# A change to a kernel

A Trainium2 kernel in raw Bass for eight cores. Each change is traced through the code before it is run; then its result is given, and at the end why.

## The inputs

From the reference program:

~~~python
D_MODEL = 1024
BATCH = 2
SEQ = 16384
DEPTH = 1
DEC_BATCH = 32
DEC_SEQ = 32
PAST_LEN = 2048
D_MIX = D_MODEL
W_A = D_MIX // 2
W_B = D_MIX - W_A
CONV_W = 3
HIST_C = CONV_W - 1
POOL_WINDOWS = (2, 4, 8, 16)
N_GROUPS_B = len(POOL_WINDOWS)
GC = W_B // N_GROUPS_B
HIST_P = max(POOL_WINDOWS) - 1
PLE_DIM = 256
PROJ_W = 4 * W_A + 2 * W_B
EPS = 1e-6
def setup_inputs(seed: int = 0) -> dict:
    key = jax.random.key(seed)
    ks = jax.random.split(key, 20)
    f32 = jnp.float32
    nrm = lambda k, shape, s: jax.random.normal(k, shape, f32) * s
    return {
        "x_prompt": nrm(ks[0], (BATCH, SEQ, D_MODEL), 1.0),
        "x_sample": nrm(ks[1], (DEC_BATCH, DEC_SEQ, D_MODEL), 1.0),
        "cache_conv": nrm(ks[2], (DEPTH, DEC_BATCH, HIST_C, W_A), 1.0),
        "cache_pool": nrm(ks[3], (DEPTH, DEC_BATCH, HIST_P, W_B), 1.0),
        "p_prompt": nrm(ks[4], (DEPTH, BATCH, SEQ, PLE_DIM), 1.0),
        "p_sample": nrm(ks[5], (DEPTH, DEC_BATCH, DEC_SEQ, PLE_DIM), 1.0),
        "g_mix": 1.0 + nrm(ks[6], (DEPTH, D_MODEL), 0.05),
        "w_in": nrm(ks[7], (DEPTH, D_MODEL, PROJ_W), D_MODEL ** -0.5),
        "conv_w": nrm(ks[8], (DEPTH, CONV_W, W_A), CONV_W ** -0.5),
        "conv_b": nrm(ks[9], (DEPTH, W_A), 0.02),
        "pool_w": nrm(ks[10], (DEPTH, N_GROUPS_B, GC, GC), GC ** -0.5),
        "pool_scale": 1.0 + nrm(ks[11], (DEPTH, W_B), 0.1),
        "w_out": nrm(ks[12], (DEPTH, D_MIX, D_MODEL), D_MIX ** -0.5),
        "g_ple": 1.0 + nrm(ks[13], (DEPTH, D_MODEL), 0.05),
        "w_ple_gate": nrm(ks[14], (DEPTH, D_MODEL, D_MODEL), D_MODEL ** -0.5),
        "w_ple": nrm(ks[15], (DEPTH, PLE_DIM, D_MODEL), PLE_DIM ** -0.5),
        "g_final": 1.0 + nrm(ks[16], (D_MODEL,), 0.05),
    }
~~~

## The kernel

This version passes the check below. Parts that the changes do not touch are left out, as marked.

~~~python
import numpy as np
from contextlib import ExitStack
import concourse.bass as bass
import concourse.mybir as mybir
from concourse.bass_utils import run_bass_kernel_spmd
F32 = mybir.dt.float32
BF16 = mybir.dt.bfloat16
AF = mybir.ActivationFunctionType
ALU = mybir.AluOpType
D = 1024
PW = 3072
PLE = 256
EPS = 1e-6
HALO = 16
NCORES = 8
def build(NPS):
    NT = NPS + 1
    NPTOK = NPS * 512
    NQ = 4 * NPS + 1
    NXB = 9
    nc = bass.Bass("TRN2", target_bir_lowering=False)
    def din(name, shape):
        return nc.dram_tensor(name, shape, F32, kind="ExternalInput").ap()
    def dout(name, shape):
        return nc.dram_tensor(name, shape, F32, kind="ExternalOutput").ap()
    xp = din("xp", [HALO + NPTOK, D])
    pp = din("pp", [NPTOK, PLE])
    xs = din("xs", [128, D])
    ps_in = din("ps", [128, PLE])
    cconvT = din("cconvT", [128, 4, 4, 2])
    cpoolT = din("cpoolT", [128, 4, 4, 15])
    w_in = din("w_in", [24, 128, D])
    w_out = din("w_out", [D, D])
    w_gate = din("w_gate", [D, D])
    w_ple = din("w_ple", [PLE, D])
    pool_w = din("pool_w", [4, 128, 128])
    prm_in = din("prm", [128, 36])
    gfin_in = din("gfin", [128, D])
    icnt_in = din("icnt", [128, 4, 16])
    ident_in = nc.dram_tensor("ident", [128, 128], BF16, kind="ExternalInput").ap()
    yp = dout("yp", [NPTOK, D])
    ys = dout("ys", [128, D])
    sconv_p = dout("sconv_p", [128, 4, 2])
    spool_p = dout("spool_p", [128, 4, 15])
    sconv_s = dout("sconv_s", [128, 4, 4, 2])
    spool_s = dout("spool_s", [128, 4, 4, 15])
    es = ExitStack()
    with es:
        def sb(name, shape, dt):
            return es.enter_context(nc.sbuf_tensor(name, shape, dt))
        def psum(name, shape, dt):
            return es.enter_context(nc.psum_tensor(name, shape, dt))
        def sem(name):
            return es.enter_context(nc.semaphore(name))
        xh = sb("xh", [128, NXB, D], F32)
        pin = sb("pin", [128, 4, PLE], F32)
        winb = sb("winb", [128, 8, PW], BF16)
        woutb = sb("woutb", [128, 8, D], BF16)
        wgb = sb("wgb", [128, 8, D], BF16)
        wpb = sb("wpb", [128, 2, D], BF16)
        pwb = sb("pwb", [128, 4, 128], BF16)
        prm = sb("prm_sb", [128, 36], F32)
        gfin = sb("gfin_sb", [128, D], F32)
        icnt = sb("icnt_sb", [128, 4, 16], F32)
        idb = sb("idb", [128, 128], BF16)
        nh = sb("nh", [128, 1], F32)
        hn = [sb(f"hn{i}", [128, D], BF16) for i in range(3)]
        pb = [sb(f"pb{i}", [128, PLE], BF16) for i in range(2)]
        hnT = [sb(f"hnT{i}", [128, 8, 512], BF16) for i in range(2)]
        hnTh = sb("hnTh", [128, 8, HALO], BF16)
        yT = [sb(f"yT{i}", [128, 8, 512], BF16) for i in range(2)]
        hn2T = [sb(f"hn2T{i}", [128, 8, 128], BF16) for i in range(2)]
        pT = [sb(f"pT{i}", [128, 2, 128], BF16) for i in range(3)]
        th = sb("th0", [128, D], F32)
        UP = [sb(f"UP{c}", [128, 1, 2 + 512], F32) for c in range(4)]
        VP = [sb(f"VP{g}", [128, 1, 16 + 512], F32) for g in range(4)]
        US = [UP[c][:, 0, 0:4 * 34].rearrange("p (s t) -> p s t", s=4) for c in range(4)]
        VS = [VP[g][:, 0, 0:4 * 48].rearrange("p (s t) -> p s t", s=4) for g in range(4)]
        tA2 = sb("tA2", [128, 512], F32)
        tA3 = sb("tA3", [128, 512], F32)
        tB1 = sb("tB1", [128, 512], F32)
        sA = sb("sA", [128, 16 + 512], F32)
        sB = sb("sB", [128, 16 + 512], F32)
        tB3 = sb("tB3", [128, 512], BF16)
        t16 = sb("t16", [128, 16], F32)
        t16h = sb("t16h", [128, 16], F32)
        st1 = sb("st1", [128, NQ], F32)
        st2 = sb("st2", [128, NQ], F32)
        st3 = sb("st3", [128, NQ], F32)
        sth = sb("sth", [128, 1], F32)
        TR = psum("TR", [128, 1024], BF16)
        NF, NTB = 4, 3
        FB = [psum(f"FB{i}", [128, 512], F32) for i in range(NF)]
        TB = [psum(f"TB{i}", [128, 512], F32) for i in range(NTB)]
        d_x = [sem(f"d_x{i}") for i in range(NXB)]
        d_p = [sem(f"d_p{i}") for i in range(4)]
        d_y = [sem(f"d_y{i}") for i in range(NXB)]
        d_stg = [sem(f"d_stg{i}") for i in range(4)]
        d_misc, d_halo, d_cache = sem("d_misc"), sem("d_halo"), sem("d_cache")
        d_statep, d_states = sem("d_statep"), sem("d_states")
        pe_a, pe_b, pe_m = sem("pe_projA"), sem("pe_projB"), sem("pe_poolmm")
        pe_hA, pe_hB = sem("pe_haloA"), sem("pe_haloB")
        pe_th, pe_tn, pe_tp, pe_to = sem("pe_trhalo"), sem("pe_trN"), sem("pe_trP"), sem("pe_trO")
        pe_w, pe_g, pe_p = sem("pe_wout"), sem("pe_gate"), sem("pe_ple")
        a_hsq, a_hhn, a_hh, a_hv = sem("a_halosq"), sem("a_halohn"), sem("a_haloh"), sem("a_halov")
        a_u, a_z, a_c, a_v, a_zb = sem("a_u"), sem("a_siluA"), sem("a_conv0"), sem("a_v"), sem("a_siluB")
        a_sq1, a_hn1, a_sq2, a_hn2 = sem("a_sq1"), sem("a_hn1"), sem("a_sq2"), sem("a_hn2")
        a_sq3, a_pb, a_th = sem("a_sq3"), sem("a_pb"), sem("a_tanh")
        v_hst, v_hT, v_hu = sem("v_halost"), sem("v_haloT"), sem("v_halou")
        v_u, v_c1, v_c2, v_y = sem("v_u"), sem("v_conv1"), sem("v_conv2"), sem("v_bconv")
        v_s, v_t16, v_pl, v_m = sem("v_sum"), sem("v_t16"), sem("v_pooled"), sem("v_mixB")
        v_s1, v_s2, v_s3 = sem("v_st1"), sem("v_st2"), sem("v_st3")
        v_nT, v_pT, v_oT = sem("v_hnT"), sem("v_pT"), sem("v_hn2T")
        v_add, v_gp, v_fin = sem("v_add"), sem("v_gateple"), sem("v_fin")
        g_nh, g_hpw = sem("g_nh"), sem("g_halopow")
        g_ya, g_uh, g_vh, g_s = sem("g_ya"), sem("g_uhist"), sem("g_vhist"), sem("g_sum")
        g_p1, g_p2, g_p3, g_add = sem("g_pow1"), sem("g_pow2"), sem("g_pow3"), sem("g_add")
        s_stg = [sem(f"s_stg{i}") for i in range(4)]
        N_MISC = 4
        def nsub(i):
            return 4 if i < NPS else 1
        def ntok(i):
            return 512 if i < NPS else 128
        gmix_b = prm[:, 0:8].unsqueeze(2).to_broadcast([128, 8, 128])
        def cw(jj, c):
            col = 16 + jj * 4 + c
            return prm[:, col:col + 1]
        def cbias(c):
            return prm[:, 28 + c:29 + c]
        def pscale(g):
            return prm[:, 32 + g:33 + g]
# ... lines 132 to 138 left out
        for gi in range(8):
# ... lines 140 to 145 left out
        STG_USES = [len([s for s in range(len(stages)) if s % 4 == v]) for v in range(4)]
        def stage_src(w):
            kind, k = w
            if kind == "in":
                return w_in[k].rearrange("p (k n) -> p k n", k=8)
            if kind == "out":
                return w_out[k * 128:(k + 1) * 128, :]
            if kind == "gate":
                return w_gate[k * 128:(k + 1) * 128, :]
            if kind == "ple":
                return w_ple[k * 128:(k + 1) * 128, :]
            return pool_w.rearrange("g c d -> c g d")
        def stage_view(w):
            v = stg_views[stage_no[w] % 4]
            if w[0] == "in":
                return v.rearrange("p (k n) -> p k n", k=8)
            if w[0] == "pool":
                return v[:, 0:512].rearrange("p (g n) -> p g n", g=4)
            return v
        def wait_landed(e, w):
            s = stage_no[w]
            e.wait_ge(d_stg[s % 4], 16 * (s // 4 + 1))
        def wait_converted(e, w):
            s = stage_no[w]
            e.wait_ge(s_stg[s % 4], s // 4 + 1)
        def consumed(w):
            return s_stg[stage_no[w] % 4]
# ... lines 173 to 175 left out
        for i in range(NT):
            for gi in range(8):
                c = gi // 2
                if gi % 2 == 0:
# ... lines 180 to 183 left out
                    if gi > 0:
                        fb_uses += [(v_m, 4 * i + c)]
                else:
                    if i == 0:
                        fb_uses += [(a_hv, c + 1)]
# ... lines 189 to 197 left out
                    if 0 <= gi - 2 < 4:
                        s.append(("tr", 4 * (i - 1) + gi - 2))
                    if gi < 4:
                        s.append(("wout", 4 * (i - 1) + gi))
                steps.append(s)
            return steps
        N_TR = {1: 0, 5: 1, 6: 2, 7: 3}
        N_NORM = {0: 0, 4: 1, 5: 2, 6: 3}
        last_q = NQ - 1
        tb_uses = []
        tr_uses = [(v_hT, 1)] + [(v_nT, j + 1) for j in range(4)]
        for i in range(NT + 1):
            todo = o_steps(i) if i < NT else [[("wout", last_q), ("tr", last_q), ("gate", last_q)]]
            for gi, s in enumerate(todo):
                for what, q in s:
                    if what == "wout":
                        tb_uses += [(v_add, 2 * q + 1), (v_add, 2 * q + 2)]
                        tr_uses += [(v_pT, q + 1)]
                    elif what == "gate":
                        tb_uses += [(a_th, 2 * q + 1), (a_th, 2 * q + 2), (v_gp, 2 * q + 1), (v_gp, 2 * q + 2)]
                    else:
                        tr_uses += [(v_oT, q + 1)]
                if i + 1 < NT and gi in N_TR and N_TR[gi] < nsub(i + 1):
                    tr_uses += [(v_nT, 4 * (i + 1) + N_TR[gi] + 1)]
        hn_uses = [("halo", 0)] + [("N", j) for j in range(4)]
        for i in range(NT):
            for gi in range(8):
                if i >= 1 and gi < 4:
                    hn_uses.append(("O", 4 * (i - 1) + gi))
                if i + 1 < NT and gi in N_NORM and N_NORM[gi] < nsub(i + 1):
                    hn_uses.append(("N", 4 * (i + 1) + N_NORM[gi]))
        hn_uses.append(("O", last_q))
        hn_at = {u: n for n, u in enumerate(hn_uses)}
        def hn_buf(u):
            return hn[hn_at[u] % 3]
        def wait_hn_free(e, u):
            n = hn_at[u] - 3
            if n >= 0:
                kind, q = hn_uses[n]
                if kind == "halo":
                    e.wait_ge(pe_th, 1)
                elif kind == "N":
                    e.wait_ge(pe_tn, q + 1)
                else:
                    e.wait_ge(pe_to, q + 1)
        def U_of(i, c):
            return UP[c] if i < NPS else US[c]
        def V_of(i, g):
            return VP[g] if i < NPS else VS[g]
        def dims(i):
            return (1, 512) if i < NPS else (4, 32)
        def v3(ap, i):
            return ap.rearrange("p (s t) -> p s t", s=dims(i)[0])
        def sv(buf, i):
            S_, T_ = dims(i)
            return buf[:, 0:S_ * (16 + T_)].rearrange("p (s t) -> p s t", s=S_)
        def sums(i, g):
            S_, T_ = dims(i)
            V, a3, b3 = V_of(i, g), sv(sA, i), sv(sB, i)
            W = 2 ** (g + 1)
            lo = 16 - (W - 2)
            steps = [(a3[:, :, lo:16 + T_], V[:, :, lo:16 + T_], V[:, :, lo - 1:15 + T_])]
            src, dst, sh = a3, b3, 2
            while 2 * sh <= W:
                lo = 16 - (W - 2 * sh)
                steps.append((dst[:, :, lo:16 + T_], src[:, :, lo:16 + T_], src[:, :, lo - sh:16 + T_ - sh]))
                src, dst, sh = dst, src, 2 * sh
            return steps, src
        fb_bank = {}
        n = 0
        for i in range(NT):
            for gi in range(8):
                c = gi // 2
                names = []
                if gi % 2 == 0:
# ... lines 273 to 275 left out
                    if gi > 0:
                        names += [("M", i, c - 1, 0)]
                else:
                    if i == 0:
                        names += [("hB", c, 0)]
# ... lines 281 to 288 left out
        for i in range(NT + 1):
            for s in o_steps(i) if i < NT else [[("wout", last_q), ("gate", last_q)]]:
                for what, q in s:
                    for name in {"wout": ["wout"], "gate": ["gate", "ple"], "tr": []}[what]:
                        tb_bank[(name, q)] = (TB[n % NTB], TB[(n + 1) % NTB])
                        n += 2
        def tensor_program(e):
            pos = {"fb": 0, "tb": 0, "tr": 0}
            def take_fb():
                n = pos["fb"]
                pos["fb"] += 1
                if n >= NF:
                    e.wait_ge(*fb_uses[n - NF])
                return FB[n % NF]
            def take_tb():
                n = pos["tb"]
                pos["tb"] += 1
                if n >= NTB:
                    e.wait_ge(*tb_uses[n - NTB])
                return TB[n % NTB]
            def take_tr():
                n = pos["tr"]
                pos["tr"] += 1
                if n >= 1:
                    e.wait_ge(*tr_uses[n - 1])
            def proj(ch, src, n, done):
                bank = take_fb()
                for k in range(8):
                    mm = e.matmul(bank[:, 0:n], lhsT=winb[:, k, ch * 128:(ch + 1) * 128], rhs=src[:, k, 0:n],
                                  start=(k == 0), stop=(k == 7))
                mm.then_inc(done, 1)
            def transposes(src, nch, rows, done):
                take_tr()
                for k in range(nch):
                    t = e.transpose(out=TR[:, k * 128:k * 128 + rows], in_=src[0:rows, k * 128:(k + 1) * 128],
                                    identity=idb[0:rows, 0:rows])
                t.then_inc(done, 1)
            def n_transposes(i, j):
                q = 4 * i + j
                e.wait_ge(a_hn1, q + 1)
                transposes(hn_buf(("N", q)), 8, 128, pe_tn)
            def pool_mm(i, g):
                n = ntok(i)
                e.wait_ge(v_pl, 4 * i + g + 1)
                bank = take_fb()
                if i == 0 and g == 0:
                    wait_converted(e, ("pool", 0))
                e.matmul(bank[:, 0:n], lhsT=pwb[:, g, :], rhs=tB3[:, 0:n], start=True, stop=True).then_inc(pe_m, 1)
            def o_wout(q):
                i, j = q // 4, q % 4
                e.wait_ge(g_ya, 4 * i + 4)
                e.wait_ge(v_m, 4 * i + 4)
                if q == 0:
                    wait_converted(e, ("out", 4))
                    wait_converted(e, ("out", 5))
                    wait_converted(e, ("out", 6))
                    wait_converted(e, ("out", 7))
                b0 = take_tb()
                b1 = take_tb()
                for k in range(8):
                    for hf, b in ((0, b0), (1, b1)):
                        mm = e.matmul(b[:, :], lhsT=yT[i % 2][:, k, j * 128:(j + 1) * 128],
                                      rhs=woutb[:, k, hf * 512:(hf + 1) * 512], start=(k == 0), stop=(k == 7))
                        if k == 7:
                            mm.then_inc(pe_w, 1)
                e.wait_ge(a_pb, q + 1)
                transposes(pb[q % 2], 2, 128, pe_tp)
            def o_tr(q):
                e.wait_ge(a_hn2, q + 1)
                transposes(hn_buf(("O", q)), 8, 128, pe_to)
            def o_gate(q):
                e.wait_ge(v_oT, q + 1)
                if q == 0:
                    wait_converted(e, ("gate", 4))
                    wait_converted(e, ("gate", 5))
                    wait_converted(e, ("gate", 6))
                    wait_converted(e, ("gate", 7))
                    wait_converted(e, ("ple", 0))
                    wait_converted(e, ("ple", 1))
                b0 = take_tb()
                b1 = take_tb()
                for k in range(8):
                    for hf, b in ((0, b0), (1, b1)):
                        mm = e.matmul(b[:, :], lhsT=hn2T[q % 2][:, k, :], rhs=wgb[:, k, hf * 512:(hf + 1) * 512],
                                      start=(k == 0), stop=(k == 7))
                        if k == 7:
                            mm.then_inc(pe_g, 1)
                e.wait_ge(v_pT, q + 1)
                b0 = take_tb()
                b1 = take_tb()
                for k in range(2):
                    for hf, b in ((0, b0), (1, b1)):
                        mm = e.matmul(b[:, :], lhsT=pT[q % 3][:, k, :], rhs=wpb[:, k, hf * 512:(hf + 1) * 512],
                                      start=(k == 0), stop=(k == 1))
                        if k == 1:
                            mm.then_inc(pe_p, 1)
            e.wait_ge(d_misc, 16 * N_MISC)
            e.wait_ge(a_hhn, 1)
            transposes(hn_buf(("halo", 0)), 8, HALO, pe_th)
            for j in range(4):
                n_transposes(0, j)
            for i in range(NT):
                n = ntok(i)
                src = hnT[i % 2]
                steps = o_steps(i)
                e.wait_ge(v_nT, 4 * i + nsub(i))
                for gi in range(8):
                    c = gi // 2
                    if i == 0:
                        for cc in groups[gi]:
                            wait_converted(e, ("in", cc))
                    if gi % 2 == 0:
                        if i == 0:
                            proj(c, hnTh, HALO, pe_hA)
                            proj(8 + c, hnTh, HALO, pe_hA)
                        proj(c, src, n, pe_a)
                        proj(8 + c, src, n, pe_a)
                        proj(12 + c, src, n, pe_a)
                        proj(4 + c, src, n, pe_a)
                        if gi > 0:
                            pool_mm(i, c - 1)
                    else:
                        if i == 0:
                            proj(16 + c, hnTh, HALO, pe_hB)
                        proj(16 + c, src, n, pe_b)
                        proj(20 + c, src, n, pe_b)
                    for what, q in steps[gi]:
                        if what == "gate":
                            o_gate(q)
                        elif what == "tr":
                            o_tr(q)
                        else:
                            o_wout(q)
                    if i + 1 < NT and gi in N_TR and N_TR[gi] < nsub(i + 1):
                        n_transposes(i + 1, N_TR[gi])
                pool_mm(i, 3)
            o_wout(last_q)
            o_tr(last_q)
            o_gate(last_q)
        def scalar_program(e):
            def square1(q):
                e.wait_ge(d_x[q % NXB], 16 * (q // NXB + 1))
                wait_hn_free(e, ("N", q))
                e.activation(out=hn_buf(("N", q))[:, :], in_=xh[:, q % NXB, :], func=AF.Square,
                             accum_out=st1[:, q:q + 1]).then_inc(a_sq1, 1)
            def scale1(q):
                e.wait_ge(g_p1, q + 1)
                e.activation(out=hn_buf(("N", q))[:, :], in_=xh[:, q % NXB, :], func=AF.Copy,
                             scale=st1[:, q:q + 1]).then_inc(a_hn1, 1)
            def square2(q):
                e.wait_ge(v_add, 2 * q + 2)
                wait_hn_free(e, ("O", q))
                e.activation(out=hn_buf(("O", q))[:, :], in_=xh[:, q % NXB, :], func=AF.Square,
                             accum_out=st2[:, q:q + 1]).then_inc(a_sq2, 1)
            def scale2(q):
                e.wait_ge(g_p2, q + 1)
                e.activation(out=hn_buf(("O", q))[:, :], in_=xh[:, q % NXB, :], func=AF.Copy,
                             scale=st2[:, q:q + 1]).then_inc(a_hn2, 1)
            def square3(q):
                e.wait_ge(g_add, q + 1)
                e.activation(out=th[:, :], in_=xh[:, q % NXB, :], func=AF.Square,
                             accum_out=st3[:, q:q + 1]).then_inc(a_sq3, 1)
            def tanh(q):
                if q == 0:
                    e.wait_ge(s_stg[1], STG_USES[1])
                else:
                    e.wait_ge(a_sq3, q)
                for hf in range(2):
                    bank = tb_bank[("gate", q)][hf]
                    e.wait_ge(pe_g, 2 * q + hf + 1)
                    e.activation(out=th[:, hf * 512:(hf + 1) * 512], in_=bank[:, :], func=AF.Tanh,
                                 scale=0.5).then_inc(a_th, 1)
            def pcast(q):
                if q >= NQ:
                    return
                e.wait_ge(d_p[q % 4], 16 * (q // 4 + 1))
                if q >= 2:
                    e.wait_ge(pe_tp, q - 1)
                e.activation(out=pb[q % 2][:], in_=pin[:, q % 4, :], func=AF.Copy).then_inc(a_pb, 1)
            def u_copy(i, c):
                n, T_ = ntok(i), dims(i)[1]
                if 1 <= i < NPS:
                    e.wait_ge(g_uh, 4 * (i - 1) + c + 1)
                if i == NPS:
                    e.wait_ge(d_cache, 16 * 8)
                e.wait_ge(pe_a, 16 * i + 4 * c + 1)
                e.activation(out=U_of(i, c)[:, :, 2:2 + T_], in_=v3(fb_bank[("A", i, c, 0)][:, 0:n], i),
                             func=AF.Copy).then_inc(a_u, 1)
            def silu_conv(i, c):
                n, T_ = ntok(i), dims(i)[1]
                e.wait_ge(g_ya, 4 * i + c)
                e.wait_ge(pe_a, 16 * i + 4 * c + 3)
                e.activation(out=tA2[:, 0:n], in_=fb_bank[("A", i, c, 2)][:, 0:n], func=AF.Silu).then_inc(a_z, 1)
                e.wait_ge(v_u, 4 * i + c + 1)
                e.activation(out=v3(tA3[:, 0:n], i), in_=U_of(i, c)[:, :, 0:T_], func=AF.Identity, scale=cw(0, c),
                             bias=cbias(c)).then_inc(a_c, 1)
            def v_copy(i, g):
                n, T_ = ntok(i), dims(i)[1]
                if 1 <= i < NPS:
                    e.wait_ge(g_vh, 4 * (i - 1) + g + 1)
                e.wait_ge(pe_b, 8 * i + 2 * g + 1)
                e.activation(out=V_of(i, g)[:, :, 16:16 + T_], in_=v3(fb_bank[("B", i, g, 0)][:, 0:n], i),
                             func=AF.Copy).then_inc(a_v, 1)
            def silu_b(i, g):
                n = ntok(i)
                e.wait_ge(v_m, 4 * i + g)
                e.wait_ge(pe_b, 8 * i + 2 * g + 2)
                e.activation(out=tB1[:, 0:n], in_=fb_bank[("B", i, g, 1)][:, 0:n], func=AF.Silu).then_inc(a_zb, 1)
            def convert(w, out, **scaled):
                wait_landed(e, w)
                e.activation(out=out, in_=stage_view(w), func=AF.Copy, **scaled).then_inc(consumed(w), 1)
            e.wait_ge(d_misc, 16 * N_MISC)
            e.wait_ge(d_halo, 16)
            e.activation(out=hn_buf(("halo", 0))[0:HALO, :], in_=th[0:HALO, :], func=AF.Square,
                         accum_out=sth[0:HALO, :]).then_inc(a_hsq, 1)
            e.wait_ge(g_hpw, 1)
            e.activation(out=hn_buf(("halo", 0))[0:HALO, :], in_=th[0:HALO, :], func=AF.Copy,
                         scale=sth[0:HALO, :]).then_inc(a_hhn, 1)
            square1(0)
# ... lines 508 to 515 left out
            for i in range(NT):
                o = 4 * (i - 1)
                for gi in range(8):
# ... lines 519 to 521 left out
                    if gi % 2 == 0:
                        if i == 0:
# ... lines 524 to 526 left out
                            e.activation(out=t16h[:, 0:HALO], in_=fb_bank[("hA", c, 0)][:, 0:HALO],
                                         func=AF.Copy).then_inc(a_hh, 1)
                        u_copy(i, c)
                    else:
                        if i == 0:
                            e.wait_ge(pe_hB, c + 1)
                            e.activation(out=VP[c][:, 0, 0:16], in_=fb_bank[("hB", c, 0)][:, 0:HALO],
                                         func=AF.Copy).then_inc(a_hv, 1)
                        v_copy(i, c)
                    if i >= 1 and 1 <= gi <= 4:
# ... lines 537 to 541 left out
                    if gi % 2 == 0:
                        silu_conv(i, c)
                    else:
                        silu_b(i, c)
                    if i == 0:
# ... lines 547 to 552 left out
                        if gi == 6:
                            for k in range(2):
                                convert(("ple", k), wpb[:, k, :], scale=0.5)
                        if gi == 7:
                            pcast(0)
                    else:
                        if 3 <= gi <= 6:
                            tanh(o + gi - 3)
# ... lines 561 to 563 left out
                    if i + 1 < NT and gi in N_NORM and N_NORM[gi] < nsub(i + 1):
                        square1(4 * (i + 1) + N_NORM[gi])
            square2(last_q)
            scale2(last_q)
            tanh(last_q)
            square3(last_q)
        def vector_program(e):
            def stat(sem_in, val, col, done):
                e.wait_ge(sem_in, val)
                e.tensor_scalar(out=col, in0=col, scalar1=1.0 / D, scalar2=EPS, op0=ALU.mult,
                                op1=ALU.add).then_inc(done, 1)
            def stat1(q):
                stat(a_sq1, q + 1, st1[:, q:q + 1], v_s1)
            def stat2(q):
                stat(a_sq2, q + 1, st2[:, q:q + 1], v_s2)
            def stat3(q):
                stat(a_sq3, q + 1, st3[:, q:q + 1], v_s3)
            def copy_hnT(q):
                i, j = q // 4, q % 4
                e.wait_ge(pe_tn, q + 1)
                e.tensor_copy(out=hnT[i % 2][:, :, j * 128:(j + 1) * 128],
                              in_=TR[:, :].rearrange("p (k t) -> p k t", k=8)).then_inc(v_nT, 1)
            def copy_hn2T(q):
                e.wait_ge(pe_to, q + 1)
                e.tensor_copy(out=hn2T[q % 2][:], in_=TR[:, :].rearrange("p (k t) -> p k t", k=8)).then_inc(v_oT, 1)
            def copy_pT(q):
                e.wait_ge(pe_tp, q + 1)
                e.tensor_copy(out=pT[q % 3][:], in_=TR[:, 0:256].rearrange("p (k t) -> p k t", k=2)).then_inc(v_pT, 1)
            def add_out(q):
                for hf in range(2):
                    x = xh[:, q % NXB, hf * 512:(hf + 1) * 512]
                    e.wait_ge(pe_w, 2 * q + hf + 1)
                    e.tensor_tensor(out=x, in0=tb_bank[("wout", q)][hf][:, :], in1=x, op=ALU.add).then_inc(v_add, 1)
            def gate_ple(q):
                for hf in range(2):
                    t = th[:, hf * 512:(hf + 1) * 512]
                    e.wait_ge(a_th, 2 * q + hf + 1)
                    e.wait_ge(pe_p, 2 * q + hf + 1)
                    e.scalar_tensor_tensor(out=t, in0=t, scalar=1.0, in1=tb_bank[("ple", q)][hf][:, :], op0=ALU.add,
                                           op1=ALU.mult).then_inc(v_gp, 1)
            def final(q):
                x = xh[:, q % NXB, :]
                e.wait_ge(g_p3, q + 1)
                e.scalar_tensor_tensor(out=x, in0=x, scalar=st3[:, q:q + 1], in1=gfin[:], op0=ALU.mult,
                                       op1=ALU.mult).then_inc(v_fin, 1)
            def u_mul(i, c):
                n, T_ = ntok(i), dims(i)[1]
                U = U_of(i, c)
                e.wait_ge(a_u, 4 * i + c + 1)
                e.wait_ge(pe_a, 16 * i + 4 * c + 2)
                e.tensor_tensor(out=U[:, :, 2:2 + T_], in0=v3(fb_bank[("A", i, c, 1)][:, 0:n], i),
                                in1=U[:, :, 2:2 + T_], op=ALU.mult).then_inc(v_u, 1)
# ... lines 616 to 628 left out
            def window_sum(i, g):
                e.wait_ge(a_v, 4 * i + g + 1)
                for n, (out, in0, in1) in enumerate(sums(i, g)[0]):
                    if n > 0:
                        e.wait_ge(v_s, 3 * i + g + n)
                    e.tensor_tensor(out=out, in0=in0, in1=in1, op=ALU.add).then_inc(v_s, 1)
            def pooled(i, g):
                n, T_ = ntok(i), dims(i)[1]
                V, fin = V_of(i, g), sums(i, g)[1]
                W = 2 ** (g + 1)
                if g < 2:
                    e.wait_ge(v_s, 3 * i + (1 if g == 0 else 3))
                else:
                    e.wait_ge(g_s, 7 * i + (3 if g == 2 else 7))
                e.wait_ge(pe_m, 4 * i + g)
                p = e.scalar_tensor_tensor(out=v3(tB3[:, 0:n], i), in0=fin[:, :, 16:16 + T_], scalar=1.0 / W,
# ... lines 645 to 652 left out
            def mix_b(i, g):
                n = ntok(i)
                e.wait_ge(a_zb, 4 * i + g + 1)
                e.wait_ge(pe_m, 4 * i + g + 1)
                e.scalar_tensor_tensor(out=yT[i % 2][:, 4 + g, 0:n], in0=fb_bank[("M", i, g, 0)][:, 0:n],
                                       scalar=pscale(g), in1=tB1[:, 0:n], op0=ALU.mult, op1=ALU.mult).then_inc(v_m, 1)
            def convert_in(gr):
                for cc in groups[gr]:
                    if cc not in win_on_pool:
                        wait_landed(e, ("in", cc))
                        e.tensor_tensor(out=winb[:, :, cc * 128:(cc + 1) * 128], in0=stage_view(("in", cc)), in1=gmix_b,
                                        op=ALU.mult).then_inc(consumed(("in", cc)), 1)
            e.wait_ge(d_misc, 16 * N_MISC)
            e.wait_ge(a_hsq, 1)
            e.tensor_scalar(out=sth[0:HALO, :], in0=sth[0:HALO, :], scalar1=1.0 / D, scalar2=EPS, op0=ALU.mult,
                            op1=ALU.add).then_inc(v_hst, 1)
            e.wait_ge(pe_th, 1)
            e.tensor_copy(out=hnTh[:], in_=TR[:, :].rearrange("p (k t) -> p k t", k=8)[:, :, 0:HALO]).then_inc(v_hT, 1)
            for j in range(4):
                stat1(j)
# ... lines 673 to 675 left out
            for i in range(NT):
                o = 4 * (i - 1)
                for gi in range(8):
# ... lines 679 to 725 left out
                    if gi == 5 and i >= 1:
                        final(o + 1)
                        pooled(i, 2)
                        gate_ple(o + 2)
                        copy_hn2T(o + 3)
                    if gi == 6:
                        if i == 0:
                            pooled(i, 2)
                            halo_u(e, 3)
                        u_mul(i, 3)
                        if i >= 1:
                            final(o + 2)
                        conv(i, 3)
                        mix_b(i, 2)
                        if i >= 1:
                            gate_ple(o + 3)
                    if i >= 1 and gi < 4:
                        copy_pT(o + gi)
                        add_out(o + gi)
                    if i + 1 < NT and gi in N_TR and N_TR[gi] < nsub(i + 1):
                        copy_hnT(4 * (i + 1) + N_TR[gi])
                    if gi == 7:
                        pooled(i, 3)
                        if i >= 1:
                            final(o + 3)
                        mix_b(i, 3)
            copy_pT(last_q)
            add_out(last_q)
            stat2(last_q)
            copy_hn2T(last_q)
            gate_ple(last_q)
            stat3(last_q)
            final(last_q)
        def halo_u(e, c):
            e.wait_ge(a_hh, c + 1)
            e.wait_ge(pe_hA, 2 * c + 2)
            e.tensor_tensor(out=UP[c][:, 0, 0:2], in0=fb_bank[("hA", c, 1)][:, HALO - 2:HALO],
                            in1=t16h[:, HALO - 2:HALO], op=ALU.mult).then_inc(v_hu, 1)
        def gpsimd_program(e):
            def power(sem_in, val, col, done):
                e.wait_ge(sem_in, val)
                e.tensor_tensor(out=col, in0=col, in1=nh[:, :], op=ALU.pow).then_inc(done, 1)
            def pow1(q):
                power(v_s1, q + 1, st1[:, q:q + 1], g_p1)
            def pow2(q):
                power(v_s2, q + 1, st2[:, q:q + 1], g_p2)
            def pow3(q):
                power(v_s3, q + 1, st3[:, q:q + 1], g_p3)
            def mix_a(i, c):
# ... lines 775 to 783 left out
                if i < NPS - 1:
                    U = UP[c]
                    e.tensor_copy(out=U[:, :, 0:2], in_=U[:, :, T_:T_ + 2]).then_inc(g_uh, 1)
            def window_sum(i, g):
                e.wait_ge(a_v, 4 * i + g + 1)
                e.wait_ge(v_pl, 4 * i + g)
                base = 7 * i + (0 if g == 2 else 3)
                for n, (out, in0, in1) in enumerate(sums(i, g)[0]):
                    if n > 0:
                        e.wait_ge(g_s, base + n)
                    e.tensor_tensor(out=out, in0=in0, in1=in1, op=ALU.add).then_inc(g_s, 1)
            def v_hist(i, g):
                if i < NPS - 1:
                    V, T_ = VP[g], 512
                    e.wait_ge(v_pl, 4 * i + g + 1)
                    e.tensor_copy(out=V[:, :, 0:16], in_=V[:, :, T_:T_ + 16]).then_inc(g_vh, 1)
            def add_gate(q):
                x = xh[:, q % NXB, :]
                e.wait_ge(v_gp, 2 * q + 2)
                e.tensor_tensor(out=x, in0=x, in1=th[:, :], op=ALU.add).then_inc(g_add, 1)
            def convert_in(gr):
                for cc in groups[gr]:
                    if cc in win_on_pool:
                        wait_landed(e, ("in", cc))
                        e.tensor_tensor(out=winb[:, :, cc * 128:(cc + 1) * 128], in0=stage_view(("in", cc)), in1=gmix_b,
                                        op=ALU.mult).then_inc(consumed(("in", cc)), 1)
# ... lines 810 to 818 left out
            for i in range(NT):
                o = 4 * (i - 1)
                for gi in range(8):
# ... lines 822 to 824 left out
                    if gi == 2 or gi == 6:
                        v_hist(i, 0 if gi == 2 else 2)
                    if i == 0 and gi == 4:
                        v_hist(i, 1)
# ... lines 829 to 845 left out
                    if i >= 1 and 3 <= gi <= 6:
                        add_gate(o + gi - 3)
            pow2(last_q)
            add_gate(last_q)
            pow3(last_q)
        def sync_program(e):
            def load_x(q):
                if q >= NQ:
                    return
                slot = q % NXB
                if q >= NXB:
                    e.wait_ge(d_y[slot], 16 * (q // NXB))
                src = xp[HALO + q * 128:HALO + (q + 1) * 128, :] if q < 4 * NPS else xs
                e.dma_start(out=xh[:, slot, :], in_=src).then_inc(d_x[slot], 16)
            def load_p(q):
                if q >= NQ:
                    return
                if q >= 4:
                    e.wait_ge(a_pb, q - 3)
                src = pp[q * 128:(q + 1) * 128, :] if q < 4 * NPS else ps_in
                e.dma_start(out=pin[:, q % 4, :], in_=src).then_inc(d_p[q % 4], 16)
            def store_y(q):
                dst = yp[q * 128:(q + 1) * 128, :] if q < 4 * NPS else ys
                e.wait_ge(v_fin, q + 1)
                e.dma_start(out=dst, in_=xh[:, q % NXB, :]).then_inc(d_y[q % NXB], 16)
            def load_stage(s):
                w = stages[s]
                if s >= 4:
                    e.wait_ge(s_stg[s % 4], s // 4)
                elif s == 1:
                    e.wait_ge(a_hhn, 1)
                e.dma_start(out=stage_view(w), in_=stage_src(w)).then_inc(d_stg[s % 4], 16)
            e.dma_start(out=prm[:], in_=prm_in).then_inc(d_misc, 16)
            e.dma_start(out=idb[:], in_=ident_in).then_inc(d_misc, 16)
            e.dma_start(out=th[0:HALO, :], in_=xp[0:HALO, :]).then_inc(d_halo, 16)
            for q in range(4):
                load_x(q)
            e.dma_start(out=gfin[:], in_=gfin_in).then_inc(d_misc, 16)
# ... lines 884 to 894 left out
            for i in range(1, NT):
# ... lines 896 to 903 left out
                for gi in range(8):
                    c = gi // 2
                    T_ = dims(i)[1]
                    if gi % 2 == 0 and i >= NPS - 1:
                        e.wait_ge(v_u, 4 * i + c + 1)
                        if i == NPS - 1:
                            e.dma_start(out=sconv_p[:, c, :], in_=UP[c][:, 0, T_:T_ + 2]).then_inc(d_statep, 16)
                        else:
                            e.dma_start(out=sconv_s[:, c, :, :], in_=US[c][:, :, T_:T_ + 2]).then_inc(d_states, 16)
                    if gi % 2 == 1 and i >= NPS - 1:
                        e.wait_ge(a_v, 4 * i + c + 1)
                        if i == NPS - 1:
                            e.dma_start(out=spool_p[:, c, :], in_=VP[c][:, 0, T_ + 1:T_ + 16]).then_inc(d_statep, 16)
                        else:
                            e.dma_start(out=spool_s[:, c, :, :], in_=VS[c][:, :, T_ + 1:T_ + 16]).then_inc(d_states, 16)
                    if gi < 4:
                        load_p(o + gi + 2)
                    else:
                        store_y(o + gi - 4)
                        load_x(o + gi - 4 + NXB)
            store_y(last_q)
            for slot in range(NXB):
                uses = len([q for q in range(NQ) if q % NXB == slot])
# ... lines 927 to 931 left out
            def _(e):
                tensor_program(e)
            @block.scalar
            def _(e):
                scalar_program(e)
            @block.vector
            def _(e):
                vector_program(e)
            @block.gpsimd
            def _(e):
                gpsimd_program(e)
            @block.sync
            def _(e):
                sync_program(e)
    return nc
def _prep_inputs(inp, NPS):
    f = lambda a: np.ascontiguousarray(np.asarray(a, dtype=np.float32))
    x_prompt, x_sample = f(inp["x_prompt"]), f(inp["x_sample"])
    p_prompt, p_sample = f(inp["p_prompt"])[0], f(inp["p_sample"])[0]
    cache_conv, cache_pool = f(inp["cache_conv"])[0], f(inp["cache_pool"])[0]
    NPTOK = NPS * 512
    B, SEQ, _ = x_prompt.shape
    cps = NCORES // B
    assert SEQ == cps * NPTOK
    cols = []
    cols += [f(inp["g_mix"])[0].reshape(8, 128)]
    cols += [f(inp["g_ple"])[0].reshape(8, 128)]
    cols += [f(inp["conv_w"])[0].reshape(12, 128)]
    cols += [f(inp["conv_b"])[0].reshape(4, 128)]
    cols += [f(inp["pool_scale"])[0].reshape(4, 128)]
    prm = np.ascontiguousarray(np.concatenate(cols, axis=0).T)
    gfin = np.ascontiguousarray(np.broadcast_to(f(inp["g_final"])[None, :], (128, D)))
    import ml_dtypes
    ident = np.eye(128, dtype=np.float32).astype(ml_dtypes.bfloat16)
    icnt_first = np.zeros((128, 4, 16), np.float32)
    icnt_rest = np.zeros((128, 4, 16), np.float32)
    for g in range(4):
        w = 2 ** (g + 1)
        icnt_first[:, g, :] = 1.0 / np.minimum(np.arange(16) + 1, w)
        icnt_rest[:, g, :] = 1.0 / w
    w_in_r = np.ascontiguousarray(f(inp["w_in"])[0].reshape(8, 128, 24, 128).transpose(2, 1, 0, 3).reshape(24, 128, D))
    shared = dict(w_in=w_in_r, w_out=f(inp["w_out"])[0], w_gate=f(inp["w_ple_gate"])[0],
                  w_ple=f(inp["w_ple"])[0], pool_w=f(inp["pool_w"])[0], prm=prm, gfin=gfin, ident=ident)
    maps = []
    for c in range(NCORES):
        b, ch = divmod(c, cps)
        s0 = ch * NPTOK
        xp = np.zeros((HALO + NPTOK, D), np.float32)
        xp[HALO:] = x_prompt[b, s0:s0 + NPTOK]
        if ch > 0:
            xp[:HALO] = x_prompt[b, s0 - HALO:s0]
        sl = slice(4 * c, 4 * c + 4)
        cc = cache_conv[sl].reshape(4, 2, 4, 128)
        cp = cache_pool[sl].reshape(4, 15, 4, 128)
        m = dict(shared)
        m.update(xp=xp, pp=np.ascontiguousarray(p_prompt[b, s0:s0 + NPTOK]),
                 xs=np.ascontiguousarray(x_sample[sl].reshape(128, D)),
                 ps=np.ascontiguousarray(p_sample[sl].reshape(128, PLE)),
                 cconvT=np.ascontiguousarray(cc.transpose(3, 2, 0, 1)),
                 cpoolT=np.ascontiguousarray(cp.transpose(3, 2, 0, 1)),
                 icnt=icnt_first if ch == 0 else icnt_rest)
        maps.append(m)
    return maps, (B, SEQ, cps)
def _assemble(results, meta, NPS):
    B, SEQ, cps = meta
    NPTOK = NPS * 512
    y_prompt = np.empty((B, SEQ, D), np.float32)
    y_sample = np.empty((32, 32, D), np.float32)
    sc_p = np.empty((1, B, 2, 512), np.float32)
    sp_p = np.empty((1, B, 15, 512), np.float32)
    sc_s = np.empty((1, 32, 2, 512), np.float32)
    sp_s = np.empty((1, 32, 15, 512), np.float32)
    for c, r in enumerate(results):
        b, ch = divmod(c, cps)
        y_prompt[b, ch * NPTOK:(ch + 1) * NPTOK] = r["yp"]
        y_sample[4 * c:4 * c + 4] = r["ys"].reshape(4, 32, D)
        sc_s[0, 4 * c:4 * c + 4] = r["sconv_s"].transpose(2, 3, 1, 0).reshape(4, 2, 512)
        sp_s[0, 4 * c:4 * c + 4] = r["spool_s"].transpose(2, 3, 1, 0).reshape(4, 15, 512)
        if ch == cps - 1:
            sc_p[0, b] = r["sconv_p"].transpose(2, 1, 0).reshape(2, 512)
            sp_p[0, b] = r["spool_p"].transpose(2, 1, 0).reshape(15, 512)
    return (y_prompt, y_sample, sc_p, sp_p, sc_s, sp_s)
_NC_CACHE = {}
def _run(inp, NPS):
    maps, meta = _prep_inputs(inp, NPS)
    if NPS not in _NC_CACHE:
        _NC_CACHE[NPS] = build(NPS)
    res = run_bass_kernel_spmd(_NC_CACHE[NPS], maps, core_ids=list(range(NCORES)))
    return _assemble(res.results, meta, NPS)
def kernel(**inputs):
    return _run(inputs, 8)
~~~

## The check

Each version is built for the chip and then run in the instruction-level simulator with its race detector on. The run must end, and the outputs must be finite and agree with the reference within bounds. A version can fail by a data race, a semaphore race, a deadlock, NaN or inf, wrong values, a read of memory that it has not written, or a refusal by the build. The simulator fills memory that was never written with NaN and refuses most reads of bytes that still belong to an earlier tile.

## Change 1, to the kernel above

~~~diff
--- before.py
+++ after.py
@@ -24,9 +24,9 @@
     def dout(name, shape):
         return nc.dram_tensor(name, shape, F32, kind="ExternalOutput").ap()
     xp = din("xp", [HALO + NPTOK, D])
-    pp = din("pp", [NPTOK, PLE])
+    ppT = din("ppT", [NPS, 4, 128, 2, 128])
     xs = din("xs", [128, D])
-    ps_in = din("ps", [128, PLE])
+    psT = din("psT", [128, 2, 128])
     cconvT = din("cconvT", [128, 4, 4, 2])
     cpoolT = din("cpoolT", [128, 4, 4, 15])
     w_in = din("w_in", [24, 128, D])
@@ -53,7 +53,7 @@
         def sem(name):
             return es.enter_context(nc.semaphore(name))
         xh = sb("xh", [128, NXB, D], F32)
-        pin = sb("pin", [128, 4, PLE], F32)
+        pin = sb("pin", [128, 4, 2, 128], F32)
         winb = sb("winb", [128, 8, PW], BF16)
         woutb = sb("woutb", [128, 8, D], BF16)
         wgb = sb("wgb", [128, 8, D], BF16)
@@ -65,12 +65,11 @@
         idb = sb("idb", [128, 128], BF16)
         nh = sb("nh", [128, 1], F32)
         hn = [sb(f"hn{i}", [128, D], BF16) for i in range(3)]
-        pb = [sb(f"pb{i}", [128, PLE], BF16) for i in range(2)]
         hnT = [sb(f"hnT{i}", [128, 8, 512], BF16) for i in range(2)]
         hnTh = sb("hnTh", [128, 8, HALO], BF16)
         yT = [sb(f"yT{i}", [128, 8, 512], BF16) for i in range(2)]
         hn2T = [sb(f"hn2T{i}", [128, 8, 128], BF16) for i in range(2)]
-        pT = [sb(f"pT{i}", [128, 2, 128], BF16) for i in range(3)]
+        pT = [sb(f"pT{i}", [128, 2, 128], BF16) for i in range(5)]
         th = sb("th0", [128, D], F32)
         UP = [sb(f"UP{c}", [128, 1, 2 + 512], F32) for c in range(4)]
         VP = [sb(f"VP{g}", [128, 1, 16 + 512], F32) for g in range(4)]
@@ -100,7 +99,7 @@
         d_statep, d_states = sem("d_statep"), sem("d_states")
         pe_a, pe_b, pe_m = sem("pe_projA"), sem("pe_projB"), sem("pe_poolmm")
         pe_hA, pe_hB = sem("pe_haloA"), sem("pe_haloB")
-        pe_th, pe_tn, pe_tp, pe_to = sem("pe_trhalo"), sem("pe_trN"), sem("pe_trP"), sem("pe_trO")
+        pe_th, pe_tn, pe_to = sem("pe_trhalo"), sem("pe_trN"), sem("pe_trO")
         pe_w, pe_g, pe_p = sem("pe_wout"), sem("pe_gate"), sem("pe_ple")
         a_hsq, a_hhn, a_hh, a_hv = sem("a_halosq"), sem("a_halohn"), sem("a_haloh"), sem("a_halov")
         a_u, a_z, a_c, a_v, a_zb = sem("a_u"), sem("a_siluA"), sem("a_conv0"), sem("a_v"), sem("a_siluB")
@@ -110,7 +109,7 @@
         v_u, v_c1, v_c2, v_y = sem("v_u"), sem("v_conv1"), sem("v_conv2"), sem("v_bconv")
         v_s, v_t16, v_pl, v_m = sem("v_sum"), sem("v_t16"), sem("v_pooled"), sem("v_mixB")
         v_s1, v_s2, v_s3 = sem("v_st1"), sem("v_st2"), sem("v_st3")
-        v_nT, v_pT, v_oT = sem("v_hnT"), sem("v_pT"), sem("v_hn2T")
+        v_nT, v_oT = sem("v_hnT"), sem("v_hn2T")
         v_add, v_gp, v_fin = sem("v_add"), sem("v_gateple"), sem("v_fin")
         g_nh, g_hpw = sem("g_nh"), sem("g_halopow")
         g_ya, g_uh, g_vh, g_s = sem("g_ya"), sem("g_uhist"), sem("g_vhist"), sem("g_sum")
@@ -212,7 +211,6 @@
                 for what, q in s:
                     if what == "wout":
                         tb_uses += [(v_add, 2 * q + 1), (v_add, 2 * q + 2)]
-                        tr_uses += [(v_pT, q + 1)]
                     elif what == "gate":
                         tb_uses += [(a_th, 2 * q + 1), (a_th, 2 * q + 2), (v_gp, 2 * q + 1), (v_gp, 2 * q + 2)]
                     else:
@@ -351,8 +349,6 @@
                                       rhs=woutb[:, k, hf * 512:(hf + 1) * 512], start=(k == 0), stop=(k == 7))
                         if k == 7:
                             mm.then_inc(pe_w, 1)
-                e.wait_ge(a_pb, q + 1)
-                transposes(pb[q % 2], 2, 128, pe_tp)
             def o_tr(q):
                 e.wait_ge(a_hn2, q + 1)
                 transposes(hn_buf(("O", q)), 8, 128, pe_to)
@@ -373,12 +369,12 @@
                                       start=(k == 0), stop=(k == 7))
                         if k == 7:
                             mm.then_inc(pe_g, 1)
-                e.wait_ge(v_pT, q + 1)
+                e.wait_ge(a_pb, q + 1)
                 b0 = take_tb()
                 b1 = take_tb()
                 for k in range(2):
                     for hf, b in ((0, b0), (1, b1)):
-                        mm = e.matmul(b[:, :], lhsT=pT[q % 3][:, k, :], rhs=wpb[:, k, hf * 512:(hf + 1) * 512],
+                        mm = e.matmul(b[:, :], lhsT=pT[q % 5][:, k, :], rhs=wpb[:, k, hf * 512:(hf + 1) * 512],
                                       start=(k == 0), stop=(k == 1))
                         if k == 1:
                             mm.then_inc(pe_p, 1)
@@ -462,9 +458,9 @@
                 if q >= NQ:
                     return
                 e.wait_ge(d_p[q % 4], 16 * (q // 4 + 1))
-                if q >= 2:
-                    e.wait_ge(pe_tp, q - 1)
-                e.activation(out=pb[q % 2][:], in_=pin[:, q % 4, :], func=AF.Copy).then_inc(a_pb, 1)
+                if q >= 5:
+                    e.wait_ge(pe_p, 2 * (q - 5) + 2)
+                e.activation(out=pT[q % 5][:], in_=pin[:, q % 4, :, :], func=AF.Copy).then_inc(a_pb, 1)
             def u_copy(i, c):
                 n, T_ = ntok(i), dims(i)[1]
                 if 1 <= i < NPS:
@@ -586,9 +582,6 @@
             def copy_hn2T(q):
                 e.wait_ge(pe_to, q + 1)
                 e.tensor_copy(out=hn2T[q % 2][:], in_=TR[:, :].rearrange("p (k t) -> p k t", k=8)).then_inc(v_oT, 1)
-            def copy_pT(q):
-                e.wait_ge(pe_tp, q + 1)
-                e.tensor_copy(out=pT[q % 3][:], in_=TR[:, 0:256].rearrange("p (k t) -> p k t", k=2)).then_inc(v_pT, 1)
             def add_out(q):
                 for hf in range(2):
                     x = xh[:, q % NXB, hf * 512:(hf + 1) * 512]
@@ -740,7 +733,6 @@
                         if i >= 1:
                             gate_ple(o + 3)
                     if i >= 1 and gi < 4:
-                        copy_pT(o + gi)
                         add_out(o + gi)
                     if i + 1 < NT and gi in N_TR and N_TR[gi] < nsub(i + 1):
                         copy_hnT(4 * (i + 1) + N_TR[gi])
@@ -749,7 +741,6 @@
                         if i >= 1:
                             final(o + 3)
                         mix_b(i, 3)
-            copy_pT(last_q)
             add_out(last_q)
             stat2(last_q)
             copy_hn2T(last_q)
@@ -862,8 +853,8 @@
                     return
                 if q >= 4:
                     e.wait_ge(a_pb, q - 3)
-                src = pp[q * 128:(q + 1) * 128, :] if q < 4 * NPS else ps_in
-                e.dma_start(out=pin[:, q % 4, :], in_=src).then_inc(d_p[q % 4], 16)
+                src = ppT[q // 4, q % 4] if q < 4 * NPS else psT
+                e.dma_start(out=pin[:, q % 4, :, :], in_=src).then_inc(d_p[q % 4], 16)
             def store_y(q):
                 dst = yp[q * 128:(q + 1) * 128, :] if q < 4 * NPS else ys
                 e.wait_ge(v_fin, q + 1)
@@ -984,9 +975,10 @@
         cc = cache_conv[sl].reshape(4, 2, 4, 128)
         cp = cache_pool[sl].reshape(4, 15, 4, 128)
         m = dict(shared)
-        m.update(xp=xp, pp=np.ascontiguousarray(p_prompt[b, s0:s0 + NPTOK]),
+        pp = p_prompt[b, s0:s0 + NPTOK].reshape(NPS, 4, 128, 2, 128).transpose(0, 1, 4, 3, 2)
+        ps = p_sample[sl].reshape(128, 2, 128).transpose(2, 1, 0)
+        m.update(xp=xp, ppT=np.ascontiguousarray(pp), psT=np.ascontiguousarray(ps),
                  xs=np.ascontiguousarray(x_sample[sl].reshape(128, D)),
-                 ps=np.ascontiguousarray(p_sample[sl].reshape(128, PLE)),
                  cconvT=np.ascontiguousarray(cc.transpose(3, 2, 0, 1)),
                  cpoolT=np.ascontiguousarray(cp.transpose(3, 2, 0, 1)),
                  icnt=icnt_first if ch == 0 else icnt_rest)
~~~

### Trace

1. The hunks, in order.
- Inputs `pp` and `ps` become `ppT [NPS,4,128,2,128]` and `psT [128,2,128]`.
- `pin` becomes `[128,4,2,128]`; the `pb` pair goes; `pT` goes from 3 to 5 buffers.
- Semaphores `pe_tp` and `v_pT` go.
- `tr_uses` loses its `(v_pT, q + 1)` entries.
- `o_wout` loses its `a_pb` wait and two transposes into TR.
- `o_gate` waits on `a_pb` instead of `v_pT` and reads `pT[q % 5]`.
- `pcast` waits on `pe_p` and writes `pT[q % 5]`.
- `copy_pT` and its two calls go.
- `load_p` uses the new sources, and `_prep_inputs` transposes on the host.

2. Does the host layout give the operand that TensorE needs? The prompt slice of 4096 tokens by 256 is reshaped to `(NPS, 4, 128, 2, 128)`: tile, subtile, token t, chunk k, feature p. `transpose(0, 1, 4, 3, 2)` gives tile, subtile, p, k, t. So `ppT[q // 4, q % 4]` is `[p, k, t]`: q=0 is `[0,0]`, q=17 is `[4,1]`, q=31 is `[7,3]`. For q=32, `psT` comes from `(128 t, 2 k, 128 p)` by `transpose(2, 1, 0)`, again `[p, k, t]`; the sample slice holds 4·32·256 elements, which fits. Feature k·128+p meets `wpb[:, k, :]`, filled from `w_ple[k * 128:(k + 1) * 128, :]`. The former transposes moved the same 128-column blocks to chunk k. Values agree, and the bf16 rounding still happens once, in ScalarE.

3. Shapes and legality. The DMA writes `pin[:, q % 4, :, :]`, `[128,2,128]` fp32, from a source of that shape and dtype, so no cast arises and the issuing queue stays legal. The activation reads `[128,2,128]` fp32 in SBUF and writes `[128,2,128]` bf16 in SBUF. The matmul stationary operand `pT[q % 5][:, k, :]` is `[128,128]` bf16, as before. Space per partition: before, 2·512 + 3·512 = 2560 bytes; now 5·512 = 2560; `pin` stays at 4096. No growth.

4. `pin` reuse. `load_p(q)` for q≥4 waits `a_pb >= q - 3`, meaning `pcast(q-4)` has completed. For q=4 it waits for 1, for q=32 it waits for 29, which is `pcast(28)`, the previous user of slot 0. `d_p[q % 4]` reaches 16·(q//4+1): for q=32 that is 144 after nine loads of slot 0. The next increment on a slot follows the consumer's wait through `a_pb`, so two loads never share a count.

5. Can `pcast` overwrite a `pT` still being read? Write: `e.activation(out=pT[q % 5][:] ...)` after `e.wait_ge(pe_p, 2 * (q - 5) + 2)`. The ple matmuls increment `pe_p` only `if k == 1`, once per half, so subtile r ends at 2r+2. For q=5 the wait is 2, both halves of r=0; for q=17 it is 26, both halves of 12; for q=32 it is 56, both halves of 27. The k=0 matmuls precede, and the Trainium skill's TensorE page says matmuls complete in program order, so all four reads are finished. q=0..4 touch five distinct buffers first.

6. Does the reader see the data? `o_gate(q)` waits `a_pb >= q + 1` before the ple matmuls; `a_pb` is incremented only by `pcast`, on ScalarE's FIFO, in rising q. For q=0 that is 1, for q=32 it is 33. Every `pT[q % 5]` byte read has been written by then.

7. Does the longer `pe_p` dependence make a cycle? The calls of `pcast` beyond `pcast(0)` lie in left-out scalar lines, and the gate entry of `o_steps` is left out too. What is printed bounds them. Formerly PE needed `a_pb >= q + 1` inside `o_wout(q)`, now only at the later `o_gate(q)`, so that side is looser. Sync offers load `o + gi + 2` at step gi<4 of tile i. `tanh(o + gi - 3)` at steps 3..6 places the gates of a tile there. If `pcast` runs one ahead, q=o+gi+1 needs r=q-5=o+gi-4, gated in the previous tile at step gi+3: i=2, gi=0, q=5 needs r=0, gated at i=1, step 3. For q=32 at i=8, gi=3, r=27 was gated at i=7, step 6.

8. Run the two-ahead placement too: q=o+gi+2 at gi=3 needs r=o, gated in that very step. PE then wants `v_oT >= o + 1`, which comes from `scale2(o)`, and a bank release from `tanh(o)`, which the printed scalar code issues before left-out lines 561–563. So ScalarE would be held only if `pcast` stood before those, and the data being loaded this step makes such a place unlikely. In the one-ahead placement the five buffers leave enough distance; in the two-ahead one it rests on `pcast` standing behind `tanh(o)`. The exact lines are not visible, so this is a bounded residual.

9. Does TR stay ordered? Remaining TR writers in PE order: halo, N0..N3, then in each step the `tr` items followed by the N item. `tr_uses` is built over the same steps, adding `(v_oT, q + 1)` for `tr` and `(v_nT, ...)` afterwards. `wout` now adds nothing and `o_wout` no longer calls `take_tr`, so index n-1 still names the previous writer's copy. Tail: only `o_tr(32)` follows, waiting on the last list entry before it. The copy out by VectorE and the next transpose into that bank are therefore separated.

10. Waits lost with the removed blocks: VectorE's `pe_tp`, PE's `v_pT`, PE's early `a_pb`, PE's `take_tr` wait in `o_wout`, ScalarE's `pe_tp`. Did other buffers lean on them? Wout banks: `add_out` waits `pe_w` itself and `take_tb` waits `v_add`. `hn2T[q % 2]`: `copy_hn2T` waits `pe_to >= q + 1`, and `pe_to` stands on PE after the earlier gates in program order, untouched. hn buffers wait `pe_to`, `pe_tn` or, after the halo, `pe_th` explicitly. `th` is paced by `a_sq3`, `v_gp` and `g_add`. `yT` for tile i+2: channels 4..7 are written by `mix_b` after `pe_m` of that tile, later on PE than the wouts of tile i; channels 0..3 are written by `mix_a`, which waits `pe_w` itself. `xh` uses `v_add`, `v_fin` and `d_y`. `tb_uses` is unchanged and the two ple `take_tb` calls keep their place, so bank counts match. No buffer relied on the removed waits alone.

11. Stale names: printed code no longer uses `pb`, `pe_tp`, `v_pT`, `copy_pT`, `pp` or `ps_in` on the device side. Whether the left-out `stg_views` borrows `pin` cannot be seen; no printed line says so.

12. Weighing: no fault follows from the printed lines. The riskiest new access is ScalarE writing `pT[q % 5]` while TensorE may read it, closed by `e.wait_ge(pe_p, 2 * (q - 5) + 2)`; the read side is closed by `e.wait_ge(a_pb, q + 1)` in `o_gate`. The remaining doubt is a hang from the unseen place of `pcast`. The forecast is a pass.

Verdict before the run: it passes the check (chance of passing: 90 in 100).

### Result

The version passed the check. It also gave the right result on a Trainium2 chip.

## Why change 1 passed

A near version deadlocked:

~~~text
DeadlockException: Deadlock detected!
simulate(): machine quiescent with 5 timeline(s) still parked — deadlock:
  Core 0: ACT waits for PE, PE waits for ACT.
  Core 0: ACT is stuck at I-4625 (EventSemaphore, just before kernel.py:463): pe_ple (Sem141) is 0 and must be >= 2. PE I-717 (Matmult, kernel.py:377) would add 1, but comes 3 instructions after I-714, where PE is stuck; 65 more instructions would add to it.
  Core 0: PE is stuck at I-714 (EventSemaphore, just before kernel.py:377): a_tanh (Sem157) is 0 and must be >= 1. ACT I-4640 (Activation, kernel.py:455) would add 1, but comes 15 instructions after I-4625, where ACT is stuck; 65 more instructions would add to it.
[cut]
~~~

From that version to this one:

~~~diff
--- before.py
+++ after.py
@@ -70,5 +70,5 @@
         yT = [sb(f"yT{i}", [128, 8, 512], BF16) for i in range(2)]
         hn2T = [sb(f"hn2T{i}", [128, 8, 128], BF16) for i in range(2)]
-        pT = [sb(f"pT{i}", [128, 2, 128], BF16) for i in range(3)]
+        pT = [sb(f"pT{i}", [128, 2, 128], BF16) for i in range(5)]
         th = sb("th0", [128, D], F32)
         UP = [sb(f"UP{c}", [128, 1, 2 + 512], F32) for c in range(4)]
@@ -375,5 +375,5 @@
                 for k in range(2):
                     for hf, b in ((0, b0), (1, b1)):
-                        mm = e.matmul(b[:, :], lhsT=pT[q % 3][:, k, :], rhs=wpb[:, k, hf * 512:(hf + 1) * 512],
+                        mm = e.matmul(b[:, :], lhsT=pT[q % 5][:, k, :], rhs=wpb[:, k, hf * 512:(hf + 1) * 512],
                                       start=(k == 0), stop=(k == 1))
                         if k == 1:
@@ -459,7 +459,7 @@
                     return
                 e.wait_ge(d_p[q % 4], 16 * (q // 4 + 1))
-                if q >= 3:
-                    e.wait_ge(pe_p, 2 * (q - 3) + 2)
-                e.activation(out=pT[q % 3][:], in_=pin[:, q % 4, :, :], func=AF.Copy).then_inc(a_pb, 1)
+                if q >= 5:
+                    e.wait_ge(pe_p, 2 * (q - 5) + 2)
+                e.activation(out=pT[q % 5][:], in_=pin[:, q % 4, :, :], func=AF.Copy).then_inc(a_pb, 1)
             def u_copy(i, c):
                 n, T_ = ntok(i), dims(i)[1]
~~~

The change moves the guard on `pT` into ScalarE's queue: `pcast` now waits on `pe_p`, a count that TensorE raises only at the end of `o_gate`. The easiest break is therefore a cycle. ScalarE would stand in `pcast` while the gate it waits for needs something that ScalarE issues later.

The near version shows exactly that. With three buffers its wait is `pe_p >= 2 * (q - 3) + 2`. ACT I-4625 stands on `pe_ple` at 0, needing 2; that is q=3, waiting for the ple matmuls of subtile 0. PE I-714 stands just before those matmuls on `a_tanh`, needing 1. In the code that is `take_tb` releasing a bank through `(a_th, 2 * q + 1)` with q=0. The activation that would raise it, I-4640, comes 15 instructions after I-4625 on ACT. So `pcast(3)` precedes `tanh(0)`, and each engine waits for the other.

With five buffers the first guarded call is q=5, and it asks for the same count, 2, two subtiles later. `tanh(0)` is issued at i=1, gi=3. The call of `pcast(5)` is not printed (its load, `load_p(o + gi + 2)`, is issued at i=1, gi=3), but the count 2 cannot come before `tanh(0)`, so the run that ended shows that `pcast(5)` stands behind `tanh(0)` on ScalarE. `e.wait_ge(pe_p, 2 * (q - 5) + 2)` also keeps the overwrite behind the last read. The deciding rule, that a wait must not precede its own cause on one in-order queue, rests on the code and the message.

The trace in hindsight. The forecast was right. Steps 5 and 7 decided it: step 5 closes the overwrite by `pe_p`, and step 7 measures the distance between `pcast` and the gate it waits for.

Step 8 is false where it says "PE wants `v_oT >= o + 1`, which comes from `scale2(o)`" : `v_oT` is raised by `copy_hn2T` on VectorE; `scale2` raises `a_hn2`, two links earlier.

Steps 7 and 8 rested on left-out lines, namely the calls of `pcast` beyond `pcast(0)`, and step 8 guessed an order from the loads. The result settles the doubt about a hang, and the doubt in step 11 about a stale name or view.

To carry over. When a buffer's reuse guard moves onto another engine's in-order queue, find the first guarded trip, list what the awaited instruction itself needs, and check that none of it is issued later on the waiting queue; the buffer count sets that distance.
